# A change to a kernel

A Trainium2 kernel in raw Bass. Each change is traced through the code before it is run; then its result is given, and at the end why.

## The inputs

From the reference program:

~~~python
D_MODEL = 1024
BATCH = 1
SEQ = 256
DEPTH = 1
CHUNK = 64
N_META = 16
N_HEADS = 8
HEAD_DIM = 64
V_HEAD_DIM = 2 * HEAD_DIM
ATT_QK = N_HEADS * 2 * HEAD_DIM
ATT_V = N_HEADS * V_HEAD_DIM
CONV_CH = D_MODEL
CONV_K = 31
D_FF = 2816
FFN_CONV_K = 3
QB = 128
NEG_INF = -1e30
IN_COLS = 2 * ATT_QK + ATT_V + 2 * CONV_CH + 2 * D_MODEL
N_MEM = 256
EPS = 1e-6
NEG = -1e30
A_HEADS = 16
A_HEAD_DIM = 64
A_WIDTH = A_HEADS * A_HEAD_DIM
MOBA_BLOCK = 256
MOBA_TOPK = 3
MOBA_Q_CHUNK = 32
ROPE_THETA = 10000.0
B_HEADS = 8
B_KEY_DIM = 128
B_VAL_DIM = D_MODEL // B_HEADS
B_KEY_WIDTH = B_HEADS * B_KEY_DIM
B_VAL_WIDTH = B_HEADS * B_VAL_DIM
HGRN_CHUNK = 64
X_HEADS = 4
X_HEAD_DIM = D_MODEL // X_HEADS
FFN_HIDDEN = ((8 * D_MODEL + 3 * 256 - 1) // (3 * 256)) * 256
IN_WIDTHS = (A_WIDTH, A_WIDTH, A_WIDTH, B_KEY_WIDTH, B_KEY_WIDTH, B_VAL_WIDTH, B_VAL_WIDTH, D_MODEL, D_MODEL)
IN_WIDTH = A_WIDTH * 3 + B_KEY_WIDTH * 2 + B_VAL_WIDTH * 2 + D_MODEL * 2
def setup_inputs(seed=0):
    out = dict(first_inputs(seed))
    for name, value in second_inputs(seed + 1).items():
        if name != "x":
            out[name + "_2"] = value
    return out
def setup_inputs(seed=0):
    import zlib
    import numpy as np
    out = dict(_drawn_inputs(seed))
    spreads = {}
    factors = {'lambda_k1': 3.355,
     'lambda_q2': 3.542,
     'conv_dw_b': 3.691,
     'conv_ln_b': 6.857,
     'ffn_dw_b': 3.499,
     'norm_mix_g_2': 5.071,
     'hgrn_lb_logits_2': 3.103,
     'hgrn_norm_g_2': 8.0,
     'norm_x_g_2': 8.0,
     'norm_mem_g_2': 8.0,
     'norm_ffn_g_2': 16.42,
     'final_norm_g_2': 7.768}
    for name, (base, spread) in spreads.items():
        noise = np.random.default_rng([zlib.crc32(name.encode()), seed]).standard_normal(out[name].shape)
        drawn = base * np.exp(spread * noise) if base else spread * noise
        out[name] = __import__('jax').numpy.asarray(drawn.astype(out[name].dtype))
    for name, factor in factors.items():
        out[name] = (out[name] * factor).astype(out[name].dtype)
    return out
~~~

## The kernel

This version passes the check below. Parts that the changes do not touch are left out, as marked.

~~~python
from contextlib import ExitStack
import concourse.bass as bass
from concourse import mybir
F32 = mybir.dt.float32
F32R = mybir.dt.float32r
I32 = mybir.dt.int32
ALU = mybir.AluOpType
ACT = mybir.ActivationFunctionType
AX = mybir.AxisListType.X
P = 128
D = 1024
KB = D // P
# ... lines 13 to 17 left out
TQ = T1 - Q0
# ... lines 19 to 26 left out
MAGIC = 1.5 * 2.0 ** 23
TWO_PI = (6.28125, 0.0019350051879882812, 3.0199159819e-07)
PI_IN = 3.1415925
LEVELS = (64, 32, 16, 8, 4, 2, 1)
RING = 8
KEY_SCALE = 0.5 * P ** -0.5
# ... lines 33 to 40 stand in the diff
    ("norm_mix_g_2", KB), ("lb_logits", 2 * KB), ("hgrn_norm_g_2", KB), ("norm_x_g_2", KB), ("norm_mem_g_2", KB),
    ("norm_ffn_g_2", KB), ("final_norm_g_2", KB), ("lambdas", 4 * HD), ("ones", P), ("ident", P), ("rotate", P),
    ("inv_freq", 1), ("eps6", 1), ("eps5", 1), ("causal", P), ("level_masks", len(LEVELS) * P),
]
WIDTH = dict(TABLE)
AT = {}
# ... lines 47 to 50 left out
PHASES = [
    ("heads1", 4, (0, 1, 2, 3, 0, 1, 2, 3), (2,) * 8),
    ("mem_v", 1, (0, 1, 2, 3), (2,) * 4),
# ... lines 54 to 71 left out
SPLIT = ("heads1", "mem_v", "up1", "up1_end", "down1", "down1_end", "forget", "heads2", "mix_out2", "cross_q", "up2", "up2_end", "down2", "down2_end")
# ... lines 73 to 76 left out
BANKS = {"heads1": (0, 1, 2) * 5 + (1,), "mem_v": (0, 1, 2, 0, 1, 2, 0, 1), "heads2": (0, 1) * 8}
CONV_BANK = 3
DOWN_BANK = 4
class Stream:
# ... lines 81 to 109 left out
        _, done, _, _, _, _, tiles, _ = self.at[phase]
        return i * sum(tiles) + (done + t + 1)
    def bank(self, phase, t):
        return self.at[phase][7][t]
    def before(self, phase, i, t):
        _, _, _, used, _, _, _, banks = self.at[phase]
# ... lines 116 to 122 stand in the diff
BODY = {}
BODY[('tensor', 'heads1')] = {'kv_ready': 1, 'bank_read4': 4, 'probs_ready': 4, 'bank_read6': 4, 'bank_read7': 4}
BODY[('tensor', 'heads2')] = {'roped': 2, 'bank_read7': 4, 'khs_ready': 2, 'level_ready': 16, 'bank_read2': 2, 'bank_read3': 4, 'bank_read4': 4, 'probs_ready': 4, 'bank_read5': 4, 'bank_read6': 2}
BODY[('scalar', 'heads1')] = {'bank_full4': 4, 'max_ready': 4, 'probs_ready': 4, 'bank_full6': 4, 'bank_full7': 4}
BODY[('scalar', 'up1')] = {'act_ready0': 2, 'tap0': 8, 'gate_act': 4, 'act_ready1': 2}
BODY[('scalar', 'up2')] = {'gate_act': 4}
BODY[('scalar', 'heads2')] = {'bank_full7': 4, 'diff_ready': 14, 'level_ready': 16, 'bank_full4': 4, 'max_ready': 8, 'bank_full3': 4, 'bank_full5': 4, 'bank_full6': 4}
BODY[('vector', 'heads1')] = {'bank_full4': 4, 'dve_step': 79, 'bank_read4': 4, 'bank_full6': 4, 'conv_ready': 2}
# ... lines 131 to 136 stand in the diff
class Tally:
    def __init__(self, engine):
        self.engine, self.base, self.inside, self.i, self.body = engine, {}, {}, None, {}
    def before(self, sem, k=1):
        v = self.now(sem)
        (self.base if self.i is None else self.inside)[sem.name] = \
            (self.base if self.i is None else self.inside).get(sem.name, 0 if self.i is not None else credit(sem.name)) + k
        return v
    def next(self, sem, k=1):
        self.before(sem, k)
        return self.now(sem)
    def now(self, sem, but=0):
        v = self.base.get(sem.name, credit(sem.name)) - but
        if self.i is not None:
            v = self.i * self.body.get(sem.name, 0) + (v + self.inside.get(sem.name, 0))
        return v
    def enter(self, loop, i):
        self.i, self.loop, self.inside = i, loop, {}
        self.body = BODY.get((self.engine, loop), {})
    def leave(self, iters):
        check_body(self.engine, self.loop, self.inside, self.body)
        for name, k in self.inside.items():
            self.base[name] = self.base.get(name, credit(name)) + iters * k
        self.i = None
def check_body(engine, loop, found, stated):
    assert found == stated, (engine, loop, found)
def hold(eng, sem, value):
    if not (isinstance(value, int) and value <= 0):
        eng.wait_ge(sem, value)
def blocks_kernel(nc, a):
    ctx = ExitStack()
    with ctx:
# ... lines 169 to 174 left out
        def sem(name):
            return ctx.enter_context(nc.semaphore(name))
# ... lines 177 to 180 left out
        xT = sb("xT", [P, KB, T1])
        sq = sb("sq", [P, KB, T1])
# ... lines 183 to 185 left out
        conv = sb("conv", [P, KB, TQ])
        branch = sb("branch", [P, 3 * KB, TQ])
# ... lines 188 to 191 left out
        rinv = sb("rinv", [P, T1])
        small = sb("small", [P, 96])
        parts = rounded("parts", [P, RING - HIGH, KB * CW], "ring", HIGH * KB * CW)
        x_high = rounded("x_high", [P, KB, T1], "xT")
        x_low = rounded("x_low", [P, KB, TQ], "glu")
        act_high = rounded("act_high", [P, FT, SEQ], "act")
        act_low = rounded("act_low", [P, FT, TQ], "branch")
# ... lines 199 to 204 left out
        ps = ctx.enter_context(nc.psum_tensor("ps", [P, 8, 512], F32))
# ... lines 206 to 218 left out
        ones, ident = col("ones", 0, P), col("ident", 0, P)
# ... lines 220 to 239 left out
        mem = carve(actf, 0, KB, SEQ)
        att_root = carve(actf, 2048, 2, 4 * TQ)
        vM = carve(actf, 4608, D)
        bT = conv_f = conv[:, :, :].rearrange("p a b -> p (a b)")
# ... lines 244 to 246 left out
        attf = branch[:, :, :].rearrange("p a b -> p (a b)")[:, 2 * KB * TQ:3 * KB * TQ]
# ... lines 248 to 251 left out
        sqf = sq[:, :, :].rearrange("p a b -> p (a b)")
# ... lines 253 to 287 left out
        table_in, res_in, mem_in, pos_in, out_sent = (sem(n) for n in ("table_in", "res_in", "mem_in", "pos_in", "out_sent"))
        landed = [sem(f"chunk_landed{s}") for s in range(RING)]
        tile_done = sem("tile_done")
        tile_read = [sem(f"tile_read{b}") for b in range(4)]
        bank_full = {b: sem(f"bank_full{b}") for b in range(2, 8)}
        bank_read = {b: sem(f"bank_read{b}") for b in range(2, 8)}
        dve_step, act_step, pool_step = sem("dve_step"), sem("act_step"), sem("pool_step")
        consts_ready = sem("consts_ready")
        squared, rooted, normed = sem("squared"), sem("rooted"), sem("normed")
        added, summed = sem("added"), sem("summed")
# ... lines 298 to 304 stand in the diff
        mixed = sem("mixed")
        tap0, gate_act = sem("tap0"), sem("gate_act")
        act_ready = [sem("act_ready0"), sem("act_ready1")]
        forget_ready, log_ready, cum_ready, lb_exp = sem("forget_ready"), sem("log_ready"), sem("cum_ready"), sem("lb_exp")
        angle_ready, rope_ready = sem("angle_ready"), sem("rope_ready")
        diff_ready, decay_ready, level_ready, khs_ready = (sem(n) for n in ("diff_ready", "decay_ready", "level_ready", "khs_ready"))
        hgrn_ready, tanh_ready, roped = sem("hgrn_ready"), sem("tanh_ready"), sem("roped")
        split_high, split_low = sem("split_high"), [sem("split_low0"), sem("split_low1")]
        x_high_ready, x_low_ready, hidden_high, hidden_low = (sem(n) for n in ("x_high_ready", "x_low_ready", "hidden_high", "hidden_low"))
        place_waited, diff_waited = sem("place_waited"), sem("diff_waited")
# ... lines 315 to 322 left out
            cols = slice(half * HALF_CHUNK, (half + 1) * HALF_CHUNK)
            eng.wait_ge(split_high, STREAM.split(phase, i, c) * 2 - half)
            eng.tensor_tensor(parts[:, LOW - HIGH + p, cols], ring[:, slot, cols], parts[:, p, cols].bitcast(F32), ALU.subtract)\
               .then_inc(split_low[half], 1)
        block = ctx.enter_context(nc.Block())
        @block.sync
# ... lines 329 to 335 stand in the diff
                first, _, _, _, _, slots, _, _ = STREAM.at[phase]
                for sem_, value in free:
                    sp.wait_ge(sem_, value)
                sp.dma_start(ring[:, slots[c], :], a["weights"][i * len(slots) + (first + c)]).then_inc(landed[slots[c]], 16)
            def used(phase, i, c):
                if phase in SPLIT:
# ... lines 342 to 345 left out
            for phase, iters, slots, tiles in PHASES:
                for c in range(len(slots)):
                    load(phase, 0, c, last[slots[c]])
                    if phase == "heads1" and c == 3:
                        sp.dma_start(mem[:, :, :], a["mem"]).then_inc(mem_in, 16)
                    last[slots[c]] = used(phase, 0, c)
                if iters > 1:
                    with sp.Fori(1, iters) as i:
# ... lines 354 to 368 left out
            for k in range(0, KB, 2):
                sp.wait_ge(normed, NORMS["out"] * KB + k + 2)
                sp.dma_start(a["out"][:, k:k + 2, :], xT[:, k:k + 2, 0:SEQ]).then_inc(out_sent, 16)
            sp.wait_ge(out_sent, 64)
        @block.tensor
        def _(pe):
# ... lines 375 to 401 left out
            def channel_sum(bank, src, width, ready, order=tuple(range(KB))):
                hold(pe, bank_read[bank], n.now(bank_read[bank]))
                for k in order:
                    pe.wait_ge(ready, n.next(ready))
                    mm = pe.matmul(ps[:, bank, 0:width], ones, src[:, k, 0:width], start=k == order[0], stop=k == order[-1])
                mm.then_inc(bank_full[bank], 1)
            def norm_sum_of_two(width, which, src=sq, bank=4):
                hold(pe, rooted, n.before(rooted))
                hold(pe, bank_read[bank], n.now(bank_read[bank]))
                pe.wait_ge(summed, SUMS[which])
                pe.matmul(ps[:, bank, 0:width], ones, src[:, 0, 0:width], start=True, stop=False)
                pe.wait_ge(squared, n.next(squared, KB))
# ... lines 414 to 513 left out
            def turn1(u):
                pe.wait_ge(probs_ready, n.next(probs_ready))
# ... lines 516 to 520 left out
            def values1(u):
                h = u // 2
                hold(pe, bank_read[6], n.now(bank_read[6]))
# ... lines 524 to 529 left out
            def heads1(i, start=False):
                def proj(t):
                    if t in (0, 1, 10, 11, 12, 13):
                        split_tile("heads1", i, t, x_high, x_low1, TQ, Q0)
# ... lines 534 to 536 left out
                        split_tile("heads1", i, t, x_high, x_low1, T1)
                    else:
                        pe.wait_ge(x_low_ready, 2 * KB)
                        split_tile("heads1", i, t, mem_high, mem_low, SEQ)
                if start:
                    split_chunk("heads1", 0, 0, TQ, first=0, x_low=x_low1, first_token=Q0)
                for t in range(2 * start, 5):
                    proj(t)
                if start:
                    norm_sum_of_two(SEQ, "mem", k_mem, 7)
                proj(5)
                for t in range(4):
                    pe.wait_ge(tile_read[STREAM.bank("heads1", t)], STREAM.before("heads1", i, t) + 1)
# ... lines 550 to 567 left out
            with pe.Fori(0, 3) as i:
                n.enter("heads1", i)
                heads1(i + 1)
                n.leave(3)
            for j in range(2 * HEADS):
                m, h = j // HEADS, j % HEADS
                if j == 0:
                    hold(pe, bank_read[4], n.now(bank_read[4]))
# ... lines 576 to 578 left out
            def mem_v(t):
                split_by_token("mem_v", 0, t, P * (t % 2), mem_high, mem_low)
            mem_v(0)
            mem_v(1)
            mem_v(2)
            mem_v(3)
            pe.wait_ge(meta_probs, 1)
            hold(pe, bank_read[6], n.now(bank_read[6]))
# ... lines 587 to 589 left out
            mem_v(4)
            pe.wait_ge(meta_T, 1)
            hold(pe, bank_read[7], n.before(bank_read[7]))
            for h in range(HEADS):
                mm = pe.matmul(ps[:, 7, LEAD * h:LEAD * h + LEAD], vM[0:META, h * P:h * P + P], aMT[0:META, h, :],
                               start=True, stop=True)
            mm.then_inc(bank_full[7], 1)
            def head_sums(src, width, ready, first=None):
                for b in range(4, 8):
# ... lines 599 to 614 stand in the diff
            for t in range(8):
                tile("mix_out1", 0, t, lambda k: xT[:, k, 0:TQ], TQ, ready=(mixed, 1))
            norm_sum_of_two(TQ, "ffn1")
            def ffn(up, down, width, count):
                if up == "up1":
                    split_chunk(up, 0, 0, width, first=INPUTS["ffn1"] * KB)
                else:
                    split_raw(up, "ffn2", x_high, x_low, width)
                for c in range(1, 4):
                    split_chunk(up, 0, c, width)
                with pe.Fori(1, 5) as i:
# ... lines 626 to 660 left out
            ffn("up1", "down1", TQ, 1)
            hold(pe, rooted, n.before(rooted, 2))
            for k in range(KB):
                pe.wait_ge(squared, n.next(squared))
                mm = pe.matmul(ps[:, 4, 0:SEQ], both_weight[:, k, :], sq[:, k, 0:SEQ], start=k == 0, stop=k == KB - 1)
            mm.then_inc(bank_full[4], 1)
            for k in range(KB):
                mm = pe.matmul(ps[:, 5, 0:SEQ], ones, sq[:, k, 0:SEQ], start=k == 0, stop=k == KB - 1)
# ... lines 669 to 687 left out
            def turn2(j):
                pe.wait_ge(probs_ready, n.next(probs_ready))
# ... lines 690 to 709 left out
            def hgrn_scores(h, g):
                if g == 0:
                    hold(pe, bank_read[7], n.before(bank_read[7]))
                    pe.wait_ge(khs_ready, n.next(khs_ready))
                    pe.wait_ge(level_ready, n.next(level_ready, 2))
# ... lines 715 to 719 left out
                elif g == 1:
                    hold(pe, bank_read[3], n.before(bank_read[3]))
                    pe.wait_ge(level_ready, n.next(level_ready, 4))
# ... lines 723 to 725 left out
                else:
                    hold(pe, bank_read[7], n.before(bank_read[7]))
                    pe.wait_ge(level_ready, n.next(level_ready, 2))
# ... lines 729 to 804 left out
            def turn_x(h):
                pe.wait_ge(probs_ready, n.next(probs_ready))
# ... lines 807 to 842 left out
        def _(sc):
# ... lines 844 to 899 left out
            def heads1(i, start=False):
# ... lines 901 to 904 left out
                    sc.wait_ge(tile_done, STREAM.done("heads1", i, t))
# ... lines 906 to 908 left out
                    copy_tile("heads1", i, t, qT[:, t, :], ps[:, STREAM.bank("heads1", t), 0:TQ], HD ** -0.5)
                ahead1(0)
                if start:
                    sc.wait_ge(mem_in, 16)
                    act_fn(ps[:, 6, 0:SEQ], mem[:, 0, :], ACT.Square, squared)
                    for k in range(1, KB):
                        act_fn(k_mem[:, k, :], mem[:, k, :], ACT.Square, squared)
                for t in (2, 3):
                    copy_tile("heads1", i, t, kT[:, t - 2, :], ps[:, STREAM.bank("heads1", t), 0:T1])
                ahead1(1)
                hold(sc, bank_full[7], n.now(bank_full[7]))
                copy_tile("heads1", i, 4, vN[:, 0, :], ps[:, STREAM.bank("heads1", 4), 0:CW])
                for t in range(4):
                    sc.wait_ge(tile_read[STREAM.bank("heads1", t)], STREAM.before("heads1", i, t) + 1)
                sc.activation(qM[:, bass.ds(i * 2, 2), :], qT[:, :, 0:LEAD], ACT.Copy)
                sc.activation(kM[:, bass.ds(i * 2, 2), :], kT[:, :, 0:META], ACT.Copy)
                if start:
# ... lines 926 to 928 left out
                    x_high_parts(mem_high, k_mem, SEQ, NORMS["mem"] * KB, range(4))
                sc.wait_ge(tile_done, STREAM.done("heads1", i, 5))
# ... lines 931 to 936 left out
                if start:
                    x_high_parts(mem_high, k_mem, SEQ, NORMS["mem"] * KB, range(4, KB))
                hold(sc, tile_read[STREAM.bank("heads1", 9)], STREAM.before("heads1", i, 6))
# ... lines 940 to 959 left out
                copy_tile("heads1", i, 14, k_mem[:, i * 2, :], ps[:, STREAM.bank("heads1", 14), 0:SEQ])
                output1(i, 3)
                copy_tile("heads1", i, 15, k_mem[:, i * 2 + 1, :], ps[:, STREAM.bank("heads1", 15), 0:SEQ])
                ahead1(7)
            heads1(0, True)
            with sc.Fori(0, 3) as i:
                n.enter("heads1", i)
                heads1(i + 1)
                n.leave(3)
# ... lines 969 to 972 left out
            def mem_v(t):
                copy_tile("mem_v", 0, t, v_mem[:, t % 2, t // 2 * CW:(t // 2 + 1) * CW],
                          ps[:, STREAM.bank("mem_v", t), 0:CW])
                if t in (1, 3):
                    high_parts("mem_v", 0, t // 2 + 2, STREAM.done("mem_v", 0, t))
            mem_v(0)
            mem_v(1)
            mem_v(2)
            mem_v(3)
            sc.wait_ge(bank_full[6], n.next(bank_full[6]))
            sc.activation(aMT[0:META, :, :], ps[0:META, 6, 0:LEAD * HEADS].rearrange("p (h q) -> p h q", q=LEAD),
                          ACT.Copy).then_inc(meta_T, 1)
            mem_v(4)
            sc.wait_ge(bank_full[7], n.next(bank_full[7]))
            sc.activation(att[:, :, 0:LEAD], ps[:, 7, 0:LEAD * HEADS].rearrange("p (h q) -> p h q", q=LEAD),
                          ACT.Copy).then_inc(bank_read[7], 1)
# ... lines 989 to 996 stand in the diff
                sc.wait_ge(centered, k + 1)
# ... lines 998 to 1007 stand in the diff
                sc.wait_ge(conv_scaled, k + 1)
                sc.activation(conv[:, k, :], conv[:, k, :], ACT.Silu, scale=col("conv_ln_w", k),
                              bias=col("conv_ln_b", k)).then_inc(conv_act, 1)
            def down_high(down, between=None):
                free = [STREAM.done(down, d // 4, d % 4) for d in range(8)] + [STREAM.done(down + "_end", 0, 0)]
# ... lines 1013 to 1019 left out
            def squares_of_sum(phase, src, then=None, raw=None, weight=None):
                load_table(ACT.Sqrt)
                for t in range(KB + 1):
# ... lines 1023 to 1025 left out
                    if t < KB:
                        b = STREAM.bank(phase, t)
                        sc.wait_ge(tile_read[b], STREAM.before(phase, 0, t) + 1)
                        act_fn(sq[:, t, 0:src(t).shape[-1]], src(t), ACT.Square, squared)
# ... lines 1030 to 1039 left out
            root_of_mean(4, TQ, D, "eps6", root[:, 0:TQ], rooted)
            x_high_parts(x_high, sq, TQ, NORMS["ffn1"] * KB)
# ... lines 1042 to 1047 left out
            def ffn_taps(up, weights):
                def group(phase, i, j, g):
                    hold(sc, act_ready[g % 2], n.before(act_ready[g % 2], 2))
# ... lines 1051 to 1067 left out
            with sc.Fori(0, 5) as i:
                n.enter("up1", i)
# ... lines 1070 to 1072 left out
                n.leave(5)
            group("up1_end", 0, 20, 0)
            def squares_after_down(down, src):
                load_table(ACT.Sqrt)
                for t in range(KB):
                    sc.wait_ge(tile_read[t // 2], STREAM.before(down + "_end", 0, t // 2) + 1)
                    act_fn(sq[:, t, 0:SEQ], src(t), ACT.Square, squared)
# ... lines 1080 to 1112 left out
            def decay(x):
                sc.wait_ge(diff_ready, n.next(diff_ready))
                reuse(x)
                sc.activation(el[:, x % 2, :], dl[:, x % 2, :], ACT.Exp).then_inc(decay_ready, 1)
            def cross_decay(i, h):
# ... lines 1118 to 1120 left out
                sc.activation(cross_e[:, 1, :], bh[:, P:SEQ], ACT.Exp).then_inc(decay_ready, 1)
# ... lines 1122 to 1133 left out
            def output2(i, s):
                sc.wait_ge(bank_full[6], n.now(bank_full[6]))
# ... lines 1136 to 1216 left out
            for t in range(KB):
# ... lines 1218 to 1220 left out
                sc.activation(x_high[:, t, 0:SEQ], sq[:, t, 0:SEQ], ACT.Copy).then_inc(x_high_ready, 1)
# ... lines 1222 to 1274 left out
        def _(ve):
# ... lines 1276 to 1285 left out
            def add_squares(which, src, width):
                for k in range(1, KB - 1):
                    ve.wait_ge(squared, SQUARES[which] * KB + k + 1)
                    ins = ve.tensor_tensor(src[:, 0, 0:width], src[:, 0, 0:width], src[:, k, 0:width], ALU.add)
                    if k < KB - 2:
                        step(ins)
                    else:
                        ins.then_inc(summed, 1)
            def x_low_parts(dst, src, high, width, name):
                for k in range(KB):
                    ve.wait_ge(x_high_ready, INPUTS[name] * KB + k + 1)
                    ve.tensor_tensor(dst[:, k, 0:width], src[:, k, 0:width], high[:, k, 0:width].bitcast(F32), ALU.subtract)\
                      .then_inc(x_low_ready, 1)
# ... lines 1299 to 1311 left out
            for k in range(1, KB - 1):
                ve.wait_ge(squared, SQUARES["mem"] * KB + k + 1)
# ... lines 1314 to 1316 left out
            total.then_inc(summed, 1)
# ... lines 1318 to 1326 left out
            def combine1(u):
# ... lines 1328 to 1333 left out
                ve.scalar_tensor_tensor(a1[:, 0:width], ps[:, 5, 0:width], coef[:, 0:1], a1[:, 0:width],
                                        ALU.mult, ALU.add).then_inc(probs_ready, 1)
            def glu1(i, h):
                b, g = STREAM.bank("heads1", 8 + h), STREAM.bank("heads1", 6 + h)
                ve.wait_ge(tile_read[g], STREAM.before("heads1", i, 6 + h) + 1)
                ve.wait_ge(tile_done, STREAM.done("heads1", i, 8 + h))
                ve.scalar_tensor_tensor(glu[:, i * 2 + h, TAPS - 1:TAPS - 1 + T1], tanh_b[:, h, :], 1.0,
                                        ps[:, b, 0:T1], ALU.add, ALU.mult).then_inc(tile_read[b], 1)
            def pair(j):
                return slice(j, j + 2) if isinstance(j, int) else bass.ds(j, 2)
            def conv_lead(j):
# ... lines 1345 to 1350 left out
                step(ve.tensor_tensor(conv[:, pair(j), 0:LEAD], lead_s, spread(bias, LEAD), ALU.add))
            def conv_taps(j, first, end):
                for k in range(first, end):
                    for h in range(2):
                        w = col("conv_dw_w", (j + h) * TAPS + k)
                        u = glu[:, j + h, META + k:META + k + SEQ]
                        acc = ps[:, CONV_BANK, h * SEQ:(h + 1) * SEQ]
                        if k == 0:
                            hold(ve, conv_ready, n.now(conv_ready))
                            ve.tensor_scalar(acc, u, w, col("conv_dw_b", j + h), ALU.mult, ALU.add)\
                              .then_inc(dve_step, 1)
                            n.before(dve_step)
                        elif k < TAPS - 1:
                            ve.wait_ge(dve_step, n.now(dve_step, 1))
                            ve.scalar_tensor_tensor(acc, u, w, acc, ALU.mult, ALU.add).then_inc(dve_step, 1)
                            n.before(dve_step)
                        else:
                            ve.wait_ge(dve_step, n.now(dve_step, 1 - h))
                            ve.scalar_tensor_tensor(conv[:, j + h, LEAD:TQ], u, w, acc, ALU.mult, ALU.add)\
                              .then_inc(conv_ready, 1)
                if end == TAPS:
                    n.before(conv_ready, 2)
            def pair1(i, earlier):
# ... lines 1374 to 1379 left out
                if earlier is None:
                    x_low_parts(mem_low, k_mem, mem_high, SEQ, "mem")
# ... lines 1382 to 1390 left out
                ve.wait_ge(tile_read[STREAM.bank("heads1", 9)], STREAM.before("heads1", i, 9) + 1)
# ... lines 1392 to 1400 left out
            with ve.Fori(0, 3) as i:
                n.enter("heads1", i)
                pair1(i + 1, i * 2)
                n.leave(3)
# ... lines 1405 to 1415 left out
            step(ve.tensor_tensor(sM[0:LEAD, :, :], sM[0:LEAD, :, :], spread(m_sum, META), ALU.mult))
            ve.scalar_tensor_tensor(aM[0:LEAD, :, :], sM[0:LEAD, HEADS:, :], neg_lam[0:LEAD, :], sM[0:LEAD, 0:HEADS, :],
                                    ALU.mult, ALU.add).then_inc(meta_probs, 1)
            conv_taps(6, 18, TAPS)
            n.next(bank_full[4], 2)
            ve.wait_ge(bank_full[CONV_BANK], n.next(bank_full[CONV_BANK]))
# ... lines 1422 to 1427 stand in the diff
                step(ve.reciprocal(r_g, r_g))
                step(ve.scalar_tensor_tensor(heads, heads, sub_w, r_g, ALU.mult, ALU.mult))
                ve.scalar_tensor_tensor(heads, gates[:, 4 * g:4 * g + 4, :].rearrange("p h t -> p (h t)"), 1.0, heads,
                                        ALU.add, ALU.mult).then_inc(att_gated, 1)
            n.next(bank_full[CONV_BANK])
            ve.wait_ge(bank_read[CONV_BANK], n.next(bank_read[CONV_BANK]))
            step(ve.reciprocal(rinv[:, 0:TQ], root[:, 0:TQ]))
            for k in range(KB):
                ve.tensor_tensor(conv[:, k, :], conv[:, k, :], rinv[:, 0:TQ], ALU.mult).then_inc(conv_scaled, 1)
            ve.wait_ge(bank_read[7], 1 + 4 * 4 + 1 + 1)
            gate_heads(0)
            for t in range(KB):
# ... lines 1440 to 1445 left out
                ve.scalar_tensor_tensor(xT[:, t, 0:TQ], gates[:, KB + t, :], 1.0, ps[:, b, 0:TQ], ALU.add, ALU.mult)\
                  .then_inc(tile_read[b], 1)
                ve.wait_ge(tile_read[b], STREAM.before("conv_out", 0, t) + 1)
                ve.tensor_tensor(xT[:, t, 0:TQ], xT[:, t, 0:TQ], att[:, t, :], ALU.add).then_inc(mixed, 1)
            def add_tiles(phase, dst, width, then=None, raw=None, low=None, weight=None, which=None):
                def low_raw(t):
                    ve.wait_ge(x_high_ready, INPUTS[which] * KB + t + 1)
                    ve.scalar_tensor_tensor(low[:, t, 0:SEQ], dst(t), col(weight, t), raw[:, t, 0:SEQ].bitcast(F32),
                                            ALU.mult, ALU.subtract).then_inc(x_low_ready, 1)
                for t in range(KB + 1):
# ... lines 1456 to 1460 left out
                    if t < KB:
                        b = STREAM.bank(phase, t)
                        ve.wait_ge(tile_done, STREAM.done(phase, 0, t))
                        ve.scalar_tensor_tensor(dst(t), ps[:, b, 0:width], HALF[phase], dst(t), ALU.mult, ALU.add)\
# ... lines 1465 to 1467 left out
            def inverse_root(width, roots):
                ve.wait_ge(rooted, roots)
                step(ve.reciprocal(rinv[:, 0:width], root[:, 0:width]))
# ... lines 1471 to 1480 left out
            def tables1():
# ... lines 1482 to 1485 left out
                step(ve.tensor_scalar(turns, ang, 0.15915494309189535, MAGIC, ALU.mult, ALU.add))
                step(ve.tensor_scalar(turns, turns, -MAGIC, None, ALU.add))
                for part in TWO_PI:
                    step(ve.scalar_tensor_tensor(ang, turns, -part, ang, ALU.mult, ALU.add))
                ve.tensor_scalar(sin, ang, -PI_IN, PI_IN, ALU.max, ALU.min).then_inc(angle_ready, 1)
                step(ve.tensor_scalar(ang, ang, 1.5707963267948966, None, ALU.add))
                step(ve.tensor_scalar(over, ang, 3.141592653589793, -6.283185307179586, ALU.is_gt, ALU.mult))
                step(ve.tensor_tensor(ang, ang, over, ALU.add))
# ... lines 1494 to 1499 left out
                step(ve.tensor_tensor(lb_t[:, 16:24], lb_t[:, 0:8], lb_t[:, 8:16], ALU.add))
# ... lines 1501 to 1518 left out
            def group1(phase, i, j, g):
                for e in range(4):
# ... lines 1521 to 1531 left out
                    if e >= 2:
                        ve.wait_ge(tile_read[b], STREAM.before(phase, i, t) + 1)
                        ve.wait_ge(gate_act, n.next(gate_act))
                        ve.tensor_tensor(branch[:, j + (e - 2), 0:SEQ], silu_g[:, 2 * (g % 2) + e - 2, :], acc, ALU.mult)\
                          .then_inc(act_ready[g % 2], 1)
# ... lines 1537 to 1578 left out
            def level(i, h, x):
                l, m = x % 7, LEVELS[x % 7]
                ve.wait_ge(decay_ready, n.next(decay_ready))
# ... lines 1582 to 1584 left out
                ve.tensor_tensor(ql[:, l, :].rearrange("p (b m) -> p b m", m=m), halves(qh[:, h, :], m)[:, :, 1, :],
                                 e[:, :, 1, :], ALU.mult).then_inc(level_ready, 1)
            def cross_level(i, h):
                ve.wait_ge(decay_ready, n.next(decay_ready))
                ve.tensor_tensor(kx, kh[:, i * 2 + h, 0:P], cross_e[:, 0, :], ALU.mult)
                ve.tensor_tensor(qx, qh[:, h, P:SEQ], cross_e[:, 1, :], ALU.mult).then_inc(level_ready, 1)
# ... lines 1591 to 1622 left out
            def rope_cos(x):
                step(ve.tensor_tensor(x, x, wide(cos), ALU.mult))
                ve.tensor_tensor(x, x, rope_t, ALU.add).then_inc(roped, 1)
# ... lines 1626 to 1632 left out
            def normalise2():
# ... lines 1634 to 1636 left out
                ve.tensor_scalar(p2[:, P:3 * P], p2[:, P:3 * P], rden[:, 1:2], None, ALU.mult).then_inc(probs_ready, 1)
            def silu2(i, t, x, tanh, out):
                b = STREAM.bank("heads2", t)
                ve.wait_ge(tanh_ready, n.next(tanh_ready))
                ve.scalar_tensor_tensor(out, tanh, 1.0, ps[:, b, 0:SEQ], ALU.add, ALU.mult).then_inc(tile_read[b], 1)
# ... lines 1642 to 1719 left out
            def low_mixed(t):
                ve.wait_ge(x_high_ready, INPUTS["mixed2"] * KB + t + 1)
                ve.tensor_tensor(x_low[:, t, 0:SEQ], sq[:, t, 0:SEQ], x_high[:, t, 0:SEQ].bitcast(F32), ALU.subtract)\
                  .then_inc(x_low_ready, 1)
            for t in range(KB):
# ... lines 1725 to 1729 left out
                ve.tensor_tensor(sq[:, t, 0:SEQ], xT[:, t, 0:SEQ], branch_t[:, t % 2, :], ALU.add).then_inc(mixed, 1)
# ... lines 1731 to 1748 left out
            for h in range(4):
# ... lines 1750 to 1757 left out
                ve.tensor_scalar(pX[:, 1, :], pX[:, 1, :], rden[:, 1:2], None, ALU.mult).then_inc(probs_ready, 1)
# ... lines 1759 to 1762 left out
            def group2(phase, i, j, g):
                for x in range(2):
# ... lines 1765 to 1767 left out
                    ve.tensor_tensor(taps[:, 2 * (g % 2) + x, :], ps[:, b, 0:SEQ], rinv[:, 0:SEQ], ALU.mult)\
                      .then_inc(tile_read[b], 1)
                behind(phase, i, 2 * (g % 2) * (phase == "up2"), "up2")
                for x in range(2):
# ... lines 1772 to 1774 left out
                    step(ve.tensor_tensor(ps[:, b, 0:SEQ], ps[:, b, 0:SEQ], rinv[:, 0:SEQ], ALU.mult))
# ... lines 1776 to 1779 left out
            with ve.Fori(0, 5) as i:
                n.enter("up2", i)
                group2("up2", i, i * 4, 0)
                group2("up2", i, i * 4 + 2, 1)
                n.leave(5)
# ... lines 1785 to 1787 left out
            norm(SEQ, lambda k: res2[:, k, :], lambda k: xT[:, k, 0:SEQ], "final_norm_g_2", 8)
        @block.gpsimd
        def _(gp):
            n = Tally("gpsimd")
            def low_g(phase, i, c):
                low_half(gp, phase, i, c, 0)
            def add_squares(which, first, end, width):
                for k in range(first, end):
                    gp.wait_ge(squared, SQUARES[which] * KB + k + 1)
                    if k > 1:
                        gp.wait_ge(added, n.now(added))
                    ins = gp.tensor_tensor(sq[:, 0, 0:width], sq[:, 0, 0:width], sq[:, k, 0:width], ALU.add)
                    if k < KB - 2:
                        ins.then_inc(added, 1)
                        n.before(added)
                    else:
                        ins.then_inc(summed, 1)
            def hidden_parts(j):
                for x in range(2):
                    gp.tensor_copy(act_high[:, j + x, :], branch[:, j + x, 0:SEQ]).then_inc(hidden_high, 1)
                for x in range(2):
                    gp.wait_ge(hidden_high, n.next(hidden_high))
                    gp.sem_inc(diff_waited, 1)
                    gp.tensor_tensor(act_low[:, j + x, 0:SEQ], branch[:, j + x, 0:SEQ], act_high[:, j + x, :].bitcast(F32), ALU.subtract)\
                      .then_inc(hidden_low, 1)
            def ffn_parts(up, down, made, width):
                add_squares("ffn" + up[-1], 1, 5, width)
                low_g(up, 0, 0)
                add_squares("ffn" + up[-1], 5, 7, width)
                low_g(up, 0, 1)
                with gp.Fori(0, 5) as i:
                    n.enter(up, i)
# ... lines 1820 to 1824 left out
                    n.leave(5)
# ... lines 1826 to 1833 left out
                    low_g(down + "_end", 0, d)
            def made1(phase, i, g):
                gp.wait_ge(act_ready[g], n.next(act_ready[g], 2))
            def made2(phase, i, g):
                for t in (4 * g + 2, 4 * g + 3):
                    gp.wait_ge(tile_read[STREAM.bank(phase, t)], STREAM.before(phase, i, t) + 1)
# ... lines 1840 to 1850 stand in the diff
            low_g("forget", 0, 0)
            low_g("forget", 0, 1)
            gp.wait_ge(final_ready, 1)
            for k in range(KB):
                gp.wait_ge(final_scaled, k + 1)
                gp.tensor_tensor(res2[:, k, :], res2[:, k, :], final_root, ALU.mult).then_inc(final_done, 1)
# ... lines 1857 to 1860 left out
            gp.wait_ge(cum_ready, 2)
            gp.memset(kl, 0.0).then_inc(pool_step, 1)
            gp.wait_ge(pool_step, n.next(pool_step))
            with gp.Fori(0, 4) as i:
                n.enter("heads2", i)
                gp.wait_ge(cum_ready, i * 2 + 2)
                for x in (0, 1, "low 2", 2, 3, "low 3", 4, 5, 6, "low 4", 7, 8, "low 5", 9, 10, "low 6", 11, 12, 13,
# ... lines 1868 to 1875 left out
                    hold(gp, decay_ready, n.now(decay_ready) - (x != 0))
                    n.before(decay_ready, 1 + (x % 7 == 6))
                    gp.sem_inc(diff_waited, 1)
                    gp.tensor_tensor(d[:, :, 0, :], middle, b[:, :, 0, :], ALU.subtract)
                    gp.tensor_tensor(d[:, :, 1, :], b[:, :, 1, :], middle, ALU.subtract).then_inc(diff_ready, 1)
                n.leave(4)
            low_g("mix_out2", 0, 0)
            low_g("mix_out2", 0, 1)
            add_squares("cross", 1, 2, SEQ)
            low_g("mix_out2", 0, 2)
            add_squares("cross", 2, 4, SEQ)
            low_g("mix_out2", 0, 3)
            add_squares("cross", 4, 7, SEQ)
# ... lines 1889 to 1968 left out
~~~

## The check

Each version is built for the chip and then run in the instruction-level simulator with its race detector on. The run must end, and the outputs must be finite and agree with the reference within bounds. A version can fail by a data race, a semaphore race, a deadlock, NaN or inf, wrong values, a read of memory that it has not written, or a refusal by the build. The simulator fills memory that was never written with NaN and refuses most reads of bytes that still belong to an earlier tile.

## Change 1, to the kernel above

~~~diff
--- before.py
+++ after.py
@@ -33,8 +33,8 @@
 LOG_MIN = 2.0 ** -63
 NORMS = {"mix1": 0, "mem": 1, "ffn1": 2, "mix2": 3, "out": 4}
 CW = 2 * P
-SQUARES = {"mix1": 0, "mem": 1, "ffn1": 4, "cross": 7, "ffn2": 8}
-SUMS = {"mix1": 1, "mem": 2, "ffn1": 3, "cross": 4, "ffn2": 5}
+SQUARES = {"mix1": 0, "mem": 1, "conv": 3, "ffn1": 4, "cross": 7, "ffn2": 8}
+SUMS = {"mix1": 1, "mem": 2, "conv": 3, "ffn1": 4, "cross": 5, "ffn2": 6}
 TABLE = [
     ("norm_mix_w", KB), ("subln_w", 1), ("conv_dw_w", KB * TAPS), ("conv_dw_b", KB), ("conv_ln_w", KB),
     ("conv_ln_b", KB), ("norm_ffn_w", KB), ("ffn_dw_w", 2 * FT * 3), ("ffn_dw_b", 2 * FT), ("norm_final_w", KB),
@@ -116,7 +116,7 @@
         b = banks[t]
         return i * banks.count(b) + (1 + used[b] + banks[:t].count(b))
 STREAM = Stream()
-CREDITED = ("tile_read", "bank_full", "bank_read", "probs_ready", "level_ready", "decay_ready", "conv_ready", "act_ready")
+CREDITED = ("tile_read", "bank_full", "bank_read", "probs_ready", "level_ready", "decay_ready", "conv_ready", "conv_added", "act_ready")
 INPUTS = {"mix1": 0, "mem": 1, "ffn1": 2, "mix2": 3, "mixed2": 4, "cross": 5, "ffn2": 6}
 def credit(name):
     return 1 if name.startswith(CREDITED) else 0
@@ -131,6 +131,7 @@
 BODY[('vector', 'up1')] = {'tap0': 8, 'dve_step': 8, 'gate_act': 4}
 BODY[('vector', 'heads2')] = {'tanh_ready': 4, 'decay_ready': 16, 'bank_full2': 2, 'dve_step': 22, 'bank_full7': 4, 'bank_read7': 4, 'bank_full3': 4, 'bank_read3': 4, 'bank_full4': 4, 'bank_read4': 4}
 BODY[('vector', 'up2')] = {'gate_act': 4, 'dve_step': 4}
+BODY[('gpsimd', 'heads1')] = {'conv_added': 2}
 BODY[('gpsimd', 'up1')] = {'act_ready0': 2, 'hidden_high': 4, 'act_ready1': 2}
 BODY[('gpsimd', 'heads2')] = {'decay_ready': 16}
 BODY[('gpsimd', 'up2')] = {'hidden_high': 4}
@@ -298,7 +299,7 @@
         final_scaled, final_ready, final_done = sem("final_scaled"), sem("final_ready"), sem("final_done")
         max_ready, probs_ready = sem("max_ready"), sem("probs_ready")
         kv_ready = sem("kv_ready")
-        conv_ready = sem("conv_ready")
+        conv_ready, conv_added = sem("conv_ready"), sem("conv_added")
         meta_shift, meta_exp, meta_probs, meta_T, meta_done = (sem(n) for n in ("meta_shift", "meta_exp", "meta_probs", "meta_T", "meta_done"))
         att_gated = sem("att_gated")
         centered, conv_root, conv_scaled, conv_act = (sem(n) for n in ("centered", "conv_root", "conv_scaled", "conv_act"))
@@ -329,7 +330,7 @@
         def _(sp):
             for k in range(0, KB, 2):
                 sp.dma_start(res[:, k:k + 2, :], a["h_in"][:, k:k + 2, :]).then_inc(res_in, 16)
-            for s in [*tile_read, *bank_full.values(), *bank_read.values(), probs_ready, level_ready, decay_ready, conv_ready, *act_ready]:
+            for s in [*tile_read, *bank_full.values(), *bank_read.values(), probs_ready, level_ready, decay_ready, conv_ready, conv_added, *act_ready]:
                 sp.sem_inc(s, 1)
             last = [[] for _ in range(RING)]
             def load(phase, i, c, free):
@@ -599,16 +600,25 @@
                     hold(pe, bank_read[b], n.before(bank_read[b]))
                     pe.wait_ge(ready, n.next(ready) if first is None else first + b - 3)
                     pe.matmul(ps[:, b, 0:width], ones, src(b - 4), start=True, stop=True).then_inc(bank_full[b], 1)
+            hold(pe, bank_read[CONV_BANK], n.now(bank_read[CONV_BANK]))
             pe.wait_ge(conv_ready, 1 + KB)
-            channel_sum(CONV_BANK, conv, TQ, conv_ready)
-            mem_v(5)
+            pe.wait_ge(conv_added, 1 + KB - 2)
+            pe.matmul(ps[:, CONV_BANK, 0:TQ], ones, rinv[:, 0:TQ], start=True, stop=False)
+            pe.matmul(ps[:, CONV_BANK, 0:TQ], ones, conv[:, KB - 2, :], start=False, stop=False)
+            pe.matmul(ps[:, CONV_BANK, 0:TQ], ones, conv[:, KB - 1, :], start=False, stop=True)\
+              .then_inc(bank_full[CONV_BANK], 1)
             att_first = n.before(squared, HEADS)
             head_sums(lambda j: sq[:, j, 0:TQ], TQ, squared, att_first)
+            mem_v(5)
             pe.wait_ge(centered, KB)
-            channel_sum(CONV_BANK, xT, TQ, squared)
+            pe.wait_ge(summed, SUMS["conv"])
+            pe.matmul(ps[:, CONV_BANK, 0:TQ], ones, xT[:, 0, 0:TQ], start=True, stop=False)
+            pe.wait_ge(squared, n.next(squared, KB))
+            pe.matmul(ps[:, CONV_BANK, 0:TQ], ones, xT[:, KB - 1, 0:TQ], start=False, stop=True)\
+              .then_inc(bank_full[CONV_BANK], 1)
             n.before(bank_read[CONV_BANK])
+            head_sums(lambda j: sq[:, 4 + j, 0:TQ], TQ, squared, att_first + 4)
             mem_v(6)
-            head_sums(lambda j: sq[:, 4 + j, 0:TQ], TQ, squared, att_first + 4)
             mem_v(7)
             for t in range(8):
                 tile("conv_out", 0, t, lambda k: conv[:, k, :], TQ, ready=(conv_act, 1))
@@ -989,8 +999,6 @@
             sc.wait_ge(bank_read[7], 1 + 4 * 4 + 1)
             for h in range(HEADS):
                 act_fn(sq[:, h, 0:TQ], att[:, h, :], ACT.Square, squared)
-                if h == 3:
-                    mem_v(5)
             n.next(bank_full[4])
             n.next(bank_full[CONV_BANK])
             for k in range(KB):
@@ -998,10 +1006,11 @@
                 act_fn(xT[:, k, 0:TQ], conv[:, k, :], ACT.Square, squared)
             for j in range(4):
                 root_of_mean(4 + j, TQ, P, "eps6", att_root[:, 0, j * TQ:(j + 1) * TQ], bank_read[4 + j])
+            mem_v(5)
             root_of_mean(CONV_BANK, TQ, D, "eps5", root[:, 0:TQ], bank_read[CONV_BANK])
-            mem_v(6)
             for j in range(4):
                 root_of_mean(4 + j, TQ, P, "eps6", att_root[:, 1, j * TQ:(j + 1) * TQ], bank_read[4 + j])
+            mem_v(6)
             for k in range(KB):
                 if k == 4:
                     mem_v(7)
@@ -1422,6 +1431,7 @@
             for k in range(KB):
                 ve.scalar_tensor_tensor(conv[:, k, :], ps[:, CONV_BANK, 0:TQ], -1.0 / D, conv[:, k, :], ALU.mult, ALU.add)\
                   .then_inc(centered, 1)
+            add_squares("conv", xT, TQ)
             def gate_heads(g):
                 heads = att[:, 4 * g:4 * g + 4, :].rearrange("p h t -> p (h t)")
                 r_g = att_root[:, g, :]
@@ -1840,11 +1850,25 @@
             def both(phase, i, c):
                 low_half(gp, phase, i, c, 1)
                 low_half(gp, phase, i, c, 0)
-            with gp.Fori(0, 4) as i:
+            def add_conv(j):
+                for x in range(2):
+                    gp.wait_ge(conv_added, n.now(conv_added))
+                    gp.tensor_tensor(rinv[:, 0:TQ], rinv[:, 0:TQ], conv[:, j + x, :], ALU.add).then_inc(conv_added, 1)
+                    n.before(conv_added)
+            gp.memset(rinv[:, 0:TQ], 0.0).then_inc(pool_step, 1)
+            gp.wait_ge(pool_step, n.next(pool_step))
+            for c in range(8):
+                if c == 1:
+                    gp.wait_ge(x_low_ready, KB)
+                both("heads1", 0, c)
+            with gp.Fori(0, 3) as i:
+                n.enter("heads1", i)
                 for c in range(8):
-                    if c == 1:
-                        gp.wait_ge(x_low_ready, KB)
-                    both("heads1", i, c)
+                    both("heads1", i + 1, c)
+                    if c == 4:
+                        gp.wait_ge(conv_ready, i * 2 + (1 + 2))
+                        add_conv(i * 2)
+                n.leave(3)
             for c in range(4):
                 both("mem_v", 0, c)
             ffn_parts("up1", "down1", made1, TQ)
~~~

### Trace

1. The hunks, in order.
   - `SQUARES` and `SUMS` gain "conv", and the `SUMS` of ffn1, cross and ffn2 rise by one.
   - `CREDITED`, the `conv_added` semaphore and its credit from sync are added.
   - `BODY[('gpsimd','heads1')]` is added.
   - TensorE: the two sums on bank 3 shrink to three matmuls and two matmuls. `mem_v(5)` and `mem_v(6)` move.
   - ScalarE: `mem_v(5)` and `mem_v(6)` move.
   - VectorE: `add_squares("conv", xT, TQ)` follows centering.
   - GpSimd: `rinv` is cleared, the first heads1 trip is peeled, and conv blocks are added into `rinv`.

2. Counts of `squared` and `summed`. Eight squares each for mix1, mem, the attention heads and conv put the conv squares at 25..32. `SQUARES["conv"]` = 3, so the vector wait is 24+k+1: k=1 waits 26, k=6 waits 31. TensorE takes `att_first` = 16 and advances by 8; its later `n.next(squared, KB)` gives 32, which covers block 7. Sum totals are mix1 1, mem 2, conv 3, ffn1 4. The loop `range(1, KB - 1)` issues one `summed` increment, at k=6. Blocks 0..6 go through `xT[:,0]` and block 7 separately, so all eight are covered once. The counts close.

3. `conv_added`. Sync supplies 1. In trip i=0, x=0 waits 1 and raises it to 2, and x=1 waits 2 and raises it to 3. Trip 1 starts at 1*2+1 = 3, and trip 2 ends at 7. TensorE waits `1 + KB - 2` = 7. `BODY` states 2 per trip, which agrees with two `n.before` calls. Each pool add also waits for the previous one. No other engine increments it after the credit, so this closes.

4. `conv_ready`. Credit 1, two increments per pair. GpSimd trips wait 3, 5 and 7 and read blocks 0-1, 2-3 and 4-5. Blocks 6 and 7 are multiplied directly by TensorE after `conv_ready` 9. Lead columns are written by vector steps, and `step` waits precede the final taps as far as printed. The reads of `conv` are ordered.

5. Can the pool wait at c=4 hang? In trip i+1 the vector calls `pair1(i + 1, i * 2)`, which computes the earlier pair. GpSimd has already split chunks 0..4, which hold tiles 0..9, before it waits. The printed `tile_read` wait for tile 9 in `pair1` is thus satisfiable. The place where the earlier pair's last taps stand, relative to tiles 10..15, is in left-out lines, so a cycle is neither shown nor excluded. The vector has no wait on `conv_added` itself.

6. Order around `mem_v`. TensorE now does the conv sum, head sums 0-3, `mem_v(5)`, the square sum, head sums 4-7, `mem_v(6)` and `mem_v(7)`. ScalarE does all the squares, roots of banks 4-7, `mem_v(5)`, the conv root, roots of banks 4-7, `mem_v(6)`, and later `mem_v(7)`. The head sums need four attention squares, which ScalarE issues with no dependence on `mem_v(5)`. The second head sums need `bank_read[4..7]`, released by roots that precede ScalarE's `mem_v(5)`. TensorE's square sum needs `summed` 3, and the vector reaches that after centering and the squares. No cycle appears.

7. Bank 3 sums. The first matmul has start=True and the last stop=True in each group, with no other group open in that bank. The added `hold` on `bank_read[3]` stands in place of the one inside `channel_sum`; the second sum overwrites only after `centered` reaches 8, when all vector reads of the first are complete. `rinv` is later overwritten by the vector reciprocal only after the conv root's `bank_read`, which follows TensorE's second sum through `bank_full[CONV_BANK]`, and so follows TensorE's read of `rinv`, earlier in its program order. The late end of the accumulator's life closes.

8. The early end of that life. GpSimd's printed block before the new code holds definitions; the left-out spans there lie inside function bodies. Thus `gp.memset(rinv[:, 0:TQ], 0.0).then_inc(pool_step, 1)` is its first instruction, with no preceding wait. The wait that follows it directly is GpSimd's own on `pool_step`.

9. Who else writes `rinv` before the conv sum? It is declared `rinv = sb("rinv", [P, T1])`. The printed conv use takes TQ columns, and the later norms take TQ or SEQ. TQ is `T1 - Q0`, so the extra width serves a T1-wide norm, and only the mix1 input is T1 wide (`x_high` and `xT` are T1 wide, and heads1 uses `split_tile("heads1", i, t, x_high, x_low1, T1)`). The printed pattern for a norm is `ve.wait_ge(rooted, roots)` then `step(ve.reciprocal(rinv[:, 0:width], root[:, 0:width]))`. The opening vector norm itself is in left-out lines, but the buffer's size points to it writing `rinv`.

10. Is that reciprocal ordered with the memset? Its predecessors are residual DMA, ScalarE squares, sums, TensorE and the ScalarE root. The GpSimd `add_squares` printed calls begin only with ffn1, so no printed GpSimd increment enters the mix1 chain. The Trainium skill's overview says engines run in parallel and need semaphores between them. VectorE write and reads against the GpSimd write of the same columns therefore lack an order in either direction.

11. Is the result saved by the usual timing? An early memset would finish first and then be overwritten by reciprocal values; the accumulator would start from those rather than zero when trip 0 adds block 0. If the memset landed between the reciprocal and its use, normalized inputs would become zero. Nothing clears `rinv` again before `add_conv`. The unordered access comes before the wrong sum.

12. The riskiest access is the initial pool write to `rinv`. Counts, bank groups and the conv reads hold on the printed lines. A hang at c=4 rests on unseen tap placement and is less supported. The forecast is a data race on `rinv` between the pool memset and the opening vector norm, with wrong values behind it; the remaining doubt is the hidden opening norm.

Verdict before the run: it fails with a data race (chance of passing: 17 in 100).

### Result

The version passed the check.

## Why change 1 passed

A near version failed with a data race:

~~~text
PsumBankConflict: PSUM bank conflict (core 0): PE WRITE(ps) and the earlier DVE WRITE(ps) both use PSUM bank 3, partitions 0-31, and nothing orders them: the earlier instruction is DVE instruction #423 and engine PE is only synchronized with DVE instructions through #405.
[cut]
~~~

From that version to this one:

~~~diff
--- before.py
+++ after.py
@@ -117,5 +117,5 @@
         return i * banks.count(b) + (1 + used[b] + banks[:t].count(b))
 STREAM = Stream()
-CREDITED = ("tile_read", "bank_full", "bank_read", "probs_ready", "level_ready", "decay_ready", "conv_ready", "act_ready")
+CREDITED = ("tile_read", "bank_full", "bank_read", "probs_ready", "level_ready", "decay_ready", "conv_ready", "conv_added", "act_ready")
 INPUTS = {"mix1": 0, "mem": 1, "ffn1": 2, "mix2": 3, "mixed2": 4, "cross": 5, "ffn2": 6}
 def credit(name):
@@ -331,5 +331,5 @@
             for k in range(0, KB, 2):
                 sp.dma_start(res[:, k:k + 2, :], a["h_in"][:, k:k + 2, :]).then_inc(res_in, 16)
-            for s in [*tile_read, *bank_full.values(), *bank_read.values(), probs_ready, level_ready, decay_ready, conv_ready, *act_ready]:
+            for s in [*tile_read, *bank_full.values(), *bank_read.values(), probs_ready, level_ready, decay_ready, conv_ready, conv_added, *act_ready]:
                 sp.sem_inc(s, 1)
             last = [[] for _ in range(RING)]
@@ -602,7 +602,7 @@
                     pe.matmul(ps[:, b, 0:width], ones, src(b - 4), start=True, stop=True).then_inc(bank_full[b], 1)
             hold(pe, bank_read[CONV_BANK], n.now(bank_read[CONV_BANK]))
-            pe.wait_ge(conv_added, KB - 2)
+            pe.wait_ge(conv_ready, 1 + KB)
+            pe.wait_ge(conv_added, 1 + KB - 2)
             pe.matmul(ps[:, CONV_BANK, 0:TQ], ones, rinv[:, 0:TQ], start=True, stop=False)
-            pe.wait_ge(conv_ready, 1 + KB)
             pe.matmul(ps[:, CONV_BANK, 0:TQ], ones, conv[:, KB - 2, :], start=False, stop=False)
             pe.matmul(ps[:, CONV_BANK, 0:TQ], ones, conv[:, KB - 1, :], start=False, stop=True)\
~~~

The place most easily broken is bank 3 before TensorE's first conv matmul. `conv_taps` keeps its running sums there: `acc = ps[:, CONV_BANK, h * SEQ:(h + 1) * SEQ]`. Those writes raise only `dve_step`; the last tap of each block raises `conv_ready`. So `hold(pe, bank_read[CONV_BANK], ...)` does not count them.

`conv_added` does not cover them either. GpSimd adds only blocks 0 to 5 after `conv_ready` 3, 5 and 7, while `conv_taps(6, 18, TAPS)` may still be writing the bank for blocks 6 and 7.

The near version had only the hold and `pe.wait_ge(conv_added, KB - 2)` before the matmul on `rinv`, with the `conv_ready` wait after it. Its message names a PE write and DVE #423 in bank 3, with order known only through #405. Likely #423 is a tap of blocks 6 and 7, and #405 is the instruction that raises `meta_probs`, for which TensorE waits earlier.

Here `pe.wait_ge(conv_ready, 1 + KB)` stands first: credit 1 plus eight final taps is 9, so every accumulator is finished. The credit on `conv_added` shifts the count from 6 to 7, still six adds.

The rule, one bank and quadrant never open to two unordered engines, is in the message and the Trainium skill's PSUM page, which gives `PSUM_COLLISION` on trn2. Chip: not run.

The trace in hindsight. Step 9 went wrong: "the buffer's size points to it writing `rinv`". A writer was assumed from the width `T1`, and steps 10 to 12 built the race on it. Apart from GpSimd's own memset and adds, no printed line before the conv root writes `rinv`. The printed reciprocals into it are the conv one after `bank_read[CONV_BANK]` and the one in `inverse_root`, a function defined only after the `conv_out` loop, so the opening norm could not have called it. The run reported no unordered access to `rinv`. Step 11's wrong start value falls with the same assumption.

Step 7 took the `hold` on `bank_read[3]` as the guard of the first sum and never visited `acc`, the vector's use of that bank. Step 4 named `conv_ready` 9, but only for the reads of `conv`. The printed `acc = ps[:, CONV_BANK, ...]`, beside the three TensorE waits, shows which wait frees the bank. The counts in steps 2 and 3 recheck correctly.

To carry over. When part of a sum moves to another engine, check that the waits before the first matmul into a PSUM bank cover every earlier read or write there by another engine, including accumulators that no `bank_read` counts. Charge a race on a reused buffer only to a printed writer, not to its declared width.
